# A change to a kernel

A Trainium2 kernel in raw Bass. Each change is traced through the code before it is run; then its result is given, and at the end why.

## The inputs

From the reference program:

~~~python
D_MODEL = 1024
BATCH = 1
SEQ = 1024
DEPTH = 1
N_MEM = 256
HEAD_DIM = 64
N_DIL_HEADS = 8
N_FOX_HEADS = 8
DIL_WIDTH = N_DIL_HEADS * HEAD_DIM
FOX_WIDTH = N_FOX_HEADS * HEAD_DIM
MIX_WIDTH = DIL_WIDTH + FOX_WIDTH
IN_WIDTH = 3 * DIL_WIDTH + 3 * FOX_WIDTH + N_FOX_HEADS
DIL_CONFIGS = ((128, 1), (512, 4), (2048, 16))
BLOCK = 128
N_XATTN_HEADS = 4
XATTN_HEAD_DIM = D_MODEL // N_XATTN_HEADS
D_FF = 4 * D_MODEL
EPS = 1e-6
NEG = -1e30
kernel_name = "hybrid_dilated_fox_block"
_drawn_inputs = setup_inputs
def setup_inputs(seed: int = 0) -> dict:
    key = jax.random.key(seed)
    ks = jax.random.split(key, 16)
    f32 = jnp.float32
    def w(k, shape):
        return jax.random.normal(k, shape, f32) * shape[0] ** -0.5
    def gain(k):
        return 1.0 + 0.05 * jax.random.normal(k, (D_MODEL,), f32)
    return {
        "x": jax.random.normal(ks[0], (BATCH, SEQ, D_MODEL), f32),
        "mem": jax.random.normal(ks[1], (BATCH, N_MEM, D_MODEL), f32),
        "g_mix": gain(ks[2]),
        "w_in": w(ks[3], (D_MODEL, IN_WIDTH)),
        "b_forget": 0.1 * jax.random.normal(ks[4], (N_FOX_HEADS,), f32),
        "w_out": w(ks[5], (MIX_WIDTH, D_MODEL)),
        "g_xattn": gain(ks[6]),
        "g_mem": gain(ks[7]),
        "w_xq": w(ks[8], (D_MODEL, N_XATTN_HEADS * XATTN_HEAD_DIM)),
        "w_xk": w(ks[9], (D_MODEL, N_XATTN_HEADS * XATTN_HEAD_DIM)),
        "w_xv": w(ks[10], (D_MODEL, N_XATTN_HEADS * XATTN_HEAD_DIM)),
        "w_xo": w(ks[11], (N_XATTN_HEADS * XATTN_HEAD_DIM, D_MODEL)),
        "g_mlp": gain(ks[12]),
        "w_up": w(ks[13], (D_MODEL, D_FF)),
        "w_down": w(ks[14], (D_FF, D_MODEL)),
        "g_final": gain(ks[15]),
    }
def setup_inputs(seed=0):
    import zlib
    import numpy as np
    out = dict(_drawn_inputs(seed))
    spreads = {}
    factors = {'b_forget': 2.707, 'g_xattn': 8.0, 'g_mem': 7.854, 'g_mlp': 6.335}
    for name, (base, spread) in spreads.items():
        noise = np.random.default_rng([zlib.crc32(name.encode()), seed]).standard_normal(out[name].shape)
        drawn = base * np.exp(spread * noise) if base else spread * noise
        out[name] = __import__('jax').numpy.asarray(drawn.astype(out[name].dtype))
    for name, factor in factors.items():
        out[name] = (out[name] * factor).astype(out[name].dtype)
    return out
~~~

## The kernel

This version passes the check below. Parts that the changes do not touch are left out, as marked.

~~~python
import math
from contextlib import ExitStack
import numpy as np
import concourse.bass as bass
from concourse import mybir
P = 128
T = 1024
D = 1024
KT = D // P
TT = T // P
HALF = 512
N_MEM = 256
MT = N_MEM // P
HEAD = 64
PAIRS = 8
STEPS = 16
QB = T // P
# ... lines 18 to 25 left out
V_, Q_, K_, GATE_ = range(4)
PAIR_TILES = ((V_, 0), (V_, 1), (Q_, 0), (K_, 0), (Q_, 1), (K_, 1))
FIRST_TILES = ((V_, 0), (Q_, 0), (K_, 0), (GATE_, 0), (GATE_, 1), (V_, 1), (Q_, 1), (K_, 1))
PRODUCTS = 3 * KT
KEY_BLOCKS = (1, 2, 3, 8, 1, 8, 2, 7, 4, 7, 3, 6, 4, 6, 5, 5)
STEP = tuple((KEY_BLOCKS[:u].count(n), n - 1) for u, n in enumerate(KEY_BLOCKS))
S_BLOCKS = 11
def gaps():
    room = []
    for u in range(STEPS):
        n, n1 = KEY_BLOCKS[u], KEY_BLOCKS[(u + 1) % STEPS]
        first = 1.0 + 0.1 * n
        room += [first, max(0.2, 2.5 + 0.25 * n1 - 0.1 * n - first)]
    return room
def pair_steps(has_next):
    room = gaps()
# ... lines 42 to 47 stand in the diff
        order.append(("T", u))
        if u in VT_STEPS and has_next:
# ... lines 50 to 55 stand in the diff
                j, r0 = divmod(done, PRODUCTS)
# ... lines 57 to 63 stand in the diff
                    order.append(("Y", 2 * Y_STEPS.index(u) + part))
                elif u > Y_STEPS[-1] and part == 0:
                    upto = round(EARLY_PRODUCTS * (u - Y_STEPS[-1]) / (STEPS - 1 - Y_STEPS[-1]))
                    while early < upto:
                        t, r0 = divmod(early, Y_PRODUCTS)
                        r1 = min(Y_PRODUCTS, r0 + upto - early)
                        order.append(("P", t, r0, r1))
                        early += r1 - r0
            if part == 0:
                order.append(("PV", u))
    return order
X_STEPS = [("S", 0), ("S", 1), ("N", 0), ("S", 2), ("N", 1), ("Q",), ("N", 2),
           ("T", 0), ("T", 1), ("S", 3), ("S", 4), ("N", 3),
           ("T", 2), ("O", 0, 0), ("N", 4), ("S", 5),
           ("T", 3), ("O", 0, 1), ("N", 5), ("S", 6),
           ("T", 4), ("O", 1, 0), ("N", 6), ("S", 7),
           ("T", 5), ("O", 1, 1), ("N", 7),
           ("T", 6), ("O", 2, 0), ("T", 7), ("O", 2, 1), ("O", 3, 0), ("O", 3, 1)]
# ... lines 82 to 86 left out
def hybrid_layer(nc, x, mem, g_mix, w_in, b_forget, w_out, g_xattn, g_mem, w_xq, w_xk, w_xv, w_xo,
# ... lines 88 to 95 left out
    w_in_k, w_out_k, w_xq_k, w_xk_k, w_xv_k, w_xo_k, w_up_k = map(
        k_rows, (w_in, w_out, w_xq, w_xk, w_xv, w_xo, w_up))
    bias_rows = nc.dram_tensor("bias_rows", (2 * PAIRS, 8, T), f32).ap()
    base = 16 * KB + 448
    def at(name, shape, dt, kb):
        return nc.alloc_sbuf_tensor_at(name, shape, dt, offset=base + int(kb * KB))
    act_hi = at("act_hi", [P, KT, T], f32r, 0)
    act_lo = at("act_lo", [P, KT, T], f32r, 32)
    X = at("X", [P, TT, D], f32, 64)
# ... lines 105 to 120 left out
    w_hi = [at(f"w_hi{i}", [P, 1024], f32r, kb) for i, kb in enumerate(slot_kb)]
    w_lo = [at(f"w_lo{i}", [P, 1024], f32r, kb + 4) for i, kb in enumerate(slot_kb)]
    raw = [at(f"raw{i}", [P, 1024], f32, 122 + 4 * i) for i in range(2)]
    sets = [[134 + 32 * a + 16 * h for h in range(2)] for a in range(2)]
    qhl = [[at(f"qhl{a}{h}", [P, T], f32r, sets[a][h]) for h in range(2)] for a in range(2)]
    khh = [[at(f"khh{a}{h}", [P, T], f32r, sets[a][h] + 4) for h in range(2)] for a in range(2)]
    qb_ = [[at(f"qb{a}{h}", [HEAD + 4, T], f32r, sets[a][h] + 8) for h in range(2)] for a in range(2)]
    klb = [[at(f"klb{a}{h}", [HEAD + 4, T], f32r, sets[a][h] + 12) for h in range(2)] for a in range(2)]
    V = [at(f"V{a}", [P, TT, P], f32, kb) for a, kb in enumerate((198, 118))]
    vT = at("vT", [P, T], f32, 114)
    S = at("S", [P, S_BLOCKS * P], f32, 202)
# ... lines 132 to 137 stand in the diff
    gate_z = at("gate_z", [8, T], f32, 190)
    gate_e = at("gate_e", [8, T], f32, 194)
    cum = at("cum", [8, T], f32, 202)
    cum_hi = at("cum_hi", [8, T], f32r, 166)
    cum_lo = at("cum_lo", [8, T], f32r, 170)
    a_hn = [at(f"a_hn{i}", [P, D], f32, 166 + 4 * i) for i in range(2)]
    a_gain = at("a_gain", [P, D], f32, 174)
# ... lines 145 to 155 left out
    qx = at("qx", [P, KT, T], f32, 158)
# ... lines 157 to 159 left out
    a_hi = at("a_hi", [P, 4, T], f32r, 174)
    a_lo = at("a_lo", [P, 4, T], f32r, 190)
    f_hn = [at(f"f_hn{i}", [P, D], f32, 106 + 4 * i) for i in range(2)]
    f_gain = at("f_gain", [P, D], f32, 114)
    with ExitStack() as ctx:
        def sem(name):
            return ctx.enter_context(nc.semaphore(name))
        psS = [ctx.enter_context(nc.psum_tensor(f"psS{i}", [P, 1024], f32)) for i in range(2)]
        psG = [ctx.enter_context(nc.psum_tensor(f"psG{i}", [P, HALF], f32)) for i in range(2)]
# ... lines 169 to 172 left out
        bias_stored = sem("bias_stored")
        gain_loaded = [sem(f"gain_loaded{i}") for i in range(5)]
        x_loaded = [sem(f"x_loaded{i}") for i in range(TT)]
# ... lines 176 to 181 stand in the diff
        gate_hi_done = sem("gate_hi_done")
        gate_lo_done = sem("gate_lo_done")
        gate_act = sem("gate_act")
# ... lines 185 to 188 left out
        hi_done = sem("hi_done")
        lo_done = sem("lo_done")
        tile_done = sem("tile_done")
# ... lines 192 to 213 left out
        n_tr = sem("n_tr")
# ... lines 215 to 228 left out
        PRO_TILES = len(FIRST_TILES)
        B_TILES = PRO_TILES + 7 * len(PAIR_TILES)
        def S_of(u):
            n = KEY_BLOCKS[u % STEPS]
            first = 0 if u % 2 == 0 else S_BLOCKS - n
# ... lines 234 to 240 stand in the diff
        def pair_slot(par, chunk):
            return (3 * (1 - par) + chunk) % 2
        OUT_SLOTS = (3, 4, 5, 6, 0, 1, 2, 7)
        XO_SLOTS = (3, 4, 2, 1, 0, 5, 6, 7)
        X_SLOTS = (3, 4)
        MLP_SLOTS = XO_SLOTS
# ... lines 247 to 249 left out
        def raw_of(m):
            if m < 8:
                i = (0, 0, 0, 0, 1, 0, 1, 0)[m]
                return i, (1, 2, 3, 4, 1, 5, 2, 6)[m]
            return m % 2, m // 2 + (3 if m % 2 == 0 else -1)
        N_M, N_C, N_X, N_F = TT, TT + MT, 2 * TT + MT, 3 * TT + MT
        C_OUT, C_XK, C_XV, C_XQ, C_XO, C_MLP = 0, 8, 16, 24, 32, 40
# ... lines 257 to 272 left out
        def pair_cols(w, p, j):
            c = (p // 4) * 3 * HALF + {V_: 2, Q_: 0, K_: 1}[j] * HALF + (p % 4) * P
            return w[:, :, c:c + P]
        @block.sync
        def _(sp):
            def gain(i, dst, g):
                sp.dma_start(dst[:], g.rearrange("(a d) -> a d", a=1).to_broadcast([P, D])).then_inc(gain_loaded[i], 16)
            def raw_pair(p, j, col=None):
                src = w_in_k[:, :, bass.ds(col, P)] if col is not None else pair_cols(w_in_k, p, j)
                if not isinstance(p, int) or 3 * p + j:
                    sp.wait_ge(lo_done, p * 3 + j)
                    sp.sem_inc(raw_gate, 1)
                sp.dma_start(raw[0][:].rearrange("p (k n) -> p k n", n=P), src).then_inc(rawB, 16)
            def bias(heads, par):
                for h, head in enumerate(heads):
                    for side, dst in ((0, qb_), (1, klb)):
                        rows4 = bias_rows[bass.ds(head, 1), 4 * side:4 * side + 4, :].rearrange("o r n -> (o r) n")
                        sp.dma_start(dst[par][h][HEAD:HEAD + 4, :].bitcast(f32), rows4).then_inc(bias_loaded[par], 16)
            def raw_block(m, i, src, shape):
                sp.wait_ge(lo_done, m + (B_BLOCKS - 1))
                sp.dma_start(shape(raw[i]), src).then_inc(rawC[i], 16)
            for t in range(TT):
                if t == 1:
                    gain(0, a_gain, g_mix)
                    sp.dma_start(ident[:], ident_c).then_inc(consts_loaded, 16)
# ... lines 298 to 310 stand in the diff
            for j in range(2):
                raw_pair(1, j)
            sp.wait_ge(gate_dve, 7)
            for r, src in ((4, cum_hi[:].bitcast(f32)), (5, cum_lo[:].bitcast(f32)), (2, gate_z[:]), (3, gate_e[:])):
                sp.dma_start(bias_rows[PAIRS:2 * PAIRS, r, :], src).then_inc(cum_stored, 16)
            sp.wait_ge(cum_stored, 64)
            def pair_loads(it, p, par):
# ... lines 318 to 324 left out
                bias(heads, 1 - par)
                raw_pair(p + 1, K_, k_col)
                if not static:
                    raw_pair(p + 2, V_, v_col)
                    raw_pair(p + 2, Q_, ((p + 2) // 4) * 1024 + (p + 2) * P)
                    if par == 1:
                        sp.wait_ge(max_done, p * 16 + 16)
                        sp.dma_start(mask[:], masks_c[bass.ds(turn, 1), :, :].rearrange("o p n -> (o p) n")).then_inc(mask_loaded, 16)
            with sp.Fori(0, 3) as it:
                for par in range(2):
                    pair_loads(it, it * 2 + par, par)
# ... lines 336 to 342 left out
            def out_block(m):
                if m == 4:
                    sp.wait_ge(pv_done, PAIRS * STEPS)
                else:
                    before = max([n for n in range(m) if raw_of(n)[0] == raw_of(m)[0]], default=-1)
                    sp.wait_ge(lo_done, B_BLOCKS + before + 1)
                sp.dma_start(rows(raw[raw_of(m)[0]]), two_rows(w_out_k, m // 4, m % 4)).then_inc(rawC[raw_of(m)[0]], 16)
            out_block(0)
            for t in range(TT):
                sp.wait_ge(yt_done, 2 * t + 2)
                sp.dma_start(X[:, t, 0:LAST_COL], x_t[t][:, 0:LAST_COL]).then_inc(x_loaded[t], 16)
# ... lines 354 to 357 left out
            for i in range(2):
                sp.wait_ge(yt_done, 2 * TT + i + 1)
                for t in range(4 * i, 4 * i + 4):
                    sp.dma_start(X[:, t, LAST_COL:D], x_t[t][:, LAST_COL:D]).then_inc(x_rest[i], 16)
# ... lines 362 to 372 left out
            for m in range(8):
                raw_block(C_XO + m, m % 2, two_rows(w_xo_k, m // 4, m % 4), rows)
                if m == 5:
                    sp.wait_ge(tile_done, G_XO)
# ... lines 377 to 383 left out
            sp.wait_ge(tile_done, G_MLP + (GROUPS - 1) * MLP_TILES + 8)
# ... lines 385 to 391 left out
        def _(pe):
# ... lines 393 to 401 left out
            def proj(j, chunk, half, r0, r1, slots):
                for r in range(r0, r1):
                    k, part = divmod(r, 3)
                    hi, lo = col_block(*slots[chunk], k)
                    mh = act_hi[:, k, half * HALF:(half + 1) * HALF]
                    ml = act_lo[:, k, half * HALF:(half + 1) * HALF]
                    a, b = ((hi, mh), (hi, ml), (lo, mh))[part]
                    mm = nc.tensor.matmul(psG[j % 2][:], a, b, start=(r == 0), stop=(r == 23))
                    if r == 23:
                        mm.then_inc(tile_done, 1)
            def scores(par, h, qb, u):
                n = (qb + 1) * P
                rows_q = slice(qb * P, (qb + 1) * P)
                for c in range(0, n, HALF):
                    dst = psS[u % 2][:, c:min(n, c + HALF)]
                    keys = slice(c, min(n, c + HALF))
                    nc.tensor.matmul(dst, qhl[par][h][:, rows_q], khh[par][h][:, keys], start=True, stop=False)
                    mm = nc.tensor.matmul(dst, qb_[par][h][:, rows_q], klb[par][h][:, keys], start=False, stop=True)
# ... lines 420 to 425 left out
            def norm_tr(n, src):
                pe.wait_ge(n_hn, n + 1)
                if n >= 2:
                    pe.wait_ge(n_lo, n - 1)
                for k in range(KT):
                    mm = nc.tensor.transpose(psS[n % 2][:, k * P:(k + 1) * P], src[:, k * P:(k + 1) * P], ident[:])
                mm.then_inc(n_tr, 1)
            pe.wait_ge(consts_loaded, 16)
            for t in range(TT // 2):
                norm_tr(t, a_hn[t % 2])
            slots = [(w_hi[0], w_lo[0]), (w_hi[1], w_lo[1]), first_k, (gate_hi, gate_lo)]
            for j, (chunk, half) in enumerate(FIRST_TILES):
# ... lines 438 to 441 left out
                if j < 3:
                    pe.wait_ge(lo_done, j + 1)
                if j == 3:
                    pe.wait_ge(gate_lo_done, 1)
# ... lines 446 to 454 stand in the diff
            pe.wait_ge(tile_out, PRO_TILES - 1)
            scores(0, 0, 0, 0)
            def out_product(t, r):
                k, part = divmod(r, 3)
                tok, cs = slice(t * P, (t + 1) * P), slice((k % 2) * HALF, (k % 2 + 1) * HALF)
                hi, lo = w_hi[OUT_SLOTS[k // 2]][:, cs], w_lo[OUT_SLOTS[k // 2]][:, cs]
                a, b = ((act_hi, hi), (act_hi, lo), (act_lo, hi))[part]
                return nc.tensor.matmul(psG[t % 2][:], a[:, k, tok], b, start=(r == 0), stop=(r == PRODUCTS - 1))
            def early_products(t, r0, r1):
                for r in range(r0, r1):
                    if r == 0:
                        pe.wait_ge(y_lo, 2 * TT - 1 + t)
                    if t == 0 and r % 6 == 0:
                        pe.wait_ge(lo_done, B_BLOCKS + C_OUT + r // 6 + 1)
                    out_product(t, r)
            def pair_pe(p, par, has_next):
                for ev in pair_steps(has_next):
                    kind, u = ev[0], ev[1]
                    h, qb = STEP[u % STEPS]
                    if kind == "T":
# ... lines 475 to 478 left out
                    elif kind == "QK":
                        if u >= 2:
                            pe.wait_ge(pT_done, p * 16 + (u - 1))
                        if u == STEPS:
                            pe.wait_ge(tile_out, body_tile(p, 3))
                            pe.wait_ge(bias_loaded[1 - par], bias_count(p, par))
                            scores(1 - par, 0, 0, u)
# ... lines 486 to 511 left out
                    elif kind == "G":
                        j, r0, r1 = ev[1:]
                        chunk, half = PAIR_TILES[j]
                        if r0 == 0:
                            pe.wait_ge(tile_out, body_tile(p, j - 2))
                            if half == 0:
                                pe.wait_ge(lo_done, p * 3 + (3 + chunk + 1))
                        slot = pair_slot(par, chunk)
# ... lines 520 to 547 left out
            def residual_product(g0, block0, w_slots, n0, hn, halves, before):
                for half in halves:
                    for t in range(TT):
                        g = g0 + half * TT + t
                        before(half, t)
                        if t == 0:
                            pe.wait_ge(lo_done, B_BLOCKS + block0 + 4 * half + 4)
                        pe.wait_ge(tile_out, g - 1)
                        token_tile(psG[g % 2], t, w_slots[4 * half:4 * half + 4]).then_inc(tile_done, 1)
# ... lines 557 to 567 left out
            for t in range(TT):
# ... lines 569 to 576 left out
                mm.then_inc(tile_done, 1)
# ... lines 578 to 589 left out
            with pe.Fori(0, 4) as c:
                for i in range(2):
                    pe.wait_ge(lo_done, c * 2 + (B_BLOCKS + C_XK + i + 1))
                    pe.wait_ge(tile_out, c * 2 + (G_XK + i - 1))
                    mem_chunk(G_XK + i, X_SLOTS[i]).then_inc(tile_done, 1)
            last_norm_trs(N_C, c_hn)
            def xv_step(c, i, last):
                if not last:
                    pe.wait_ge(lo_done, c * 2 + (B_BLOCKS + C_XV + i + 2))
                    if not (isinstance(c, int) and c == 0 and i == 0):
                        pe.wait_ge(tile_out, c * 4 + (G_XV + 2 * i - 1))
                    mem_chunk(1 - i, X_SLOTS[1 - i]).then_inc(tile_done, 1)
# ... lines 602 to 604 left out
                mm.then_inc(tile_done, 1)
            pe.wait_ge(lo_done, B_BLOCKS + C_XV + 1)
            pe.wait_ge(tile_out, G_XV)
            mem_chunk(0, X_SLOTS[0]).then_inc(tile_done, 1)
# ... lines 609 to 614 left out
            def q_tile(i, half, bank):
                tok = slice(half * HALF, (half + 1) * HALF)
                split_products(psG[bank][:], [(*col_block(w_hi[X_SLOTS[i]], w_lo[X_SLOTS[i]], k), act_hi[:, k, tok], act_lo[:, k, tok])
                                              for k in range(KT)]).then_inc(tile_done, 1)
            with pe.Fori(0, 3) as c:
                for i in range(2):
                    pe.wait_ge(lo_done, c * 2 + (B_BLOCKS + C_XQ + i + 1))
# ... lines 622 to 624 left out
            for n, (i, half) in enumerate(Q_LAST[:3]):
                pe.wait_ge(lo_done, B_BLOCKS + C_XQ + 7 + i)
# ... lines 627 to 646 left out
            def x_outputs(q, part):
                pe.wait_ge(sx_pT, 2 * q + 2)
                for h in (2 * part, 2 * part + 1):
# ... lines 650 to 656 left out
                    mm.then_inc(tile_done, 1)
# ... lines 658 to 668 left out
            def mlp_group(g):
                for j in range(8):
                    half, c = divmod(j, 4)
                    first = isinstance(g, int)
                    if half == 0:
                        pe.wait_ge(lo_done, g * 8 + (B_BLOCKS + C_MLP + c + 1))
# ... lines 675 to 678 left out
                    split_products(psG[j % 2][:], [(*col_block(w_hi[MLP_SLOTS[c]], w_lo[MLP_SLOTS[c]], k), act_hi[:, k, tok], act_lo[:, k, tok])
                                                   for k in range(KT)]).then_inc(tile_done, 1)
                    if first and j == 1:
                        last_norm_trs(N_X, x_hn)
                for t in range(TT):
                    for half in range(2):
                        j = 8 + 2 * t + half
                        cs = slice(half * HALF, (half + 1) * HALF)
                        if t == 0 and half == 0:
                            pe.wait_ge(lo_done, g * 8 + (B_BLOCKS + C_MLP + 8))
                        pe.wait_ge(tile_out, g * MLP_TILES + (G_MLP + j - 1))
                        tok = slice(t * P, (t + 1) * P)
                        split_products(psG[half][:], [(a_hi[:, c, tok], a_lo[:, c, tok], w_hi[MLP_SLOTS[4 + c]][:, cs], w_lo[MLP_SLOTS[4 + c]][:, cs])
                                                      for c in range(4)]).then_inc(tile_done, 1)
# ... lines 693 to 696 left out
        def _(act):
            def split_hi(dst, src, sem_, *waits):
                for s_, v in waits:
                    act.wait_ge(s_, v)
                nc.scalar.activation(dst, src, ACT.Copy).then_inc(sem_, 1)
            def sq(n, src, *waits):
# ... lines 703 to 706 left out
                nc.scalar.activation(psO[:].rearrange("p a n -> p (a n)"), src, ACT.Square, accum_out=sum_sq[:, n % 2:n % 2 + 1]).then_inc(n_sq, 1)
            def root(n):
                i = slice(n % 2, n % 2 + 1)
                act.wait_ge(n_var, n + 1)
                nc.scalar.activation(std[:, i], var[:, i], ACT.Sqrt).then_inc(n_std, 1)
            def norm_hi(n, dst):
                act.wait_ge(n_tr, n + 1)
                nc.scalar.activation(dst, psS[n % 2][:].rearrange("p (k t) -> p k t", t=P), ACT.Copy).then_inc(n_hi, 1)
            def act_tile(t):
                return act_hi[:, :, t * P:(t + 1) * P]
# ... lines 717 to 728 stand in the diff
                for h in range(2):
                    src = psG[j % 2][h * HEAD:(h + 1) * HEAD, :]
                    places = (qhl[a][h][0:HEAD, tok], qb_[a][h][0:HEAD, tok]) if chunk == Q_ else \
                             (khh[a][h][0:HEAD, tok], khh[a][h][HEAD:P, tok])
                    for dst in places:
                        e = nc.scalar.activation(dst, src, ACT.Copy, scale=1.0 / math.sqrt(HEAD) if chunk == Q_ else 1.0)
                e.then_inc(qk_hi, 1)
            for j, (chunk, half) in enumerate(FIRST_TILES):
                if chunk in (Q_, K_) and j < PRO_TILES - 1:
                    act.wait_ge(tile_done, j + 1)
                    qk_hi_out(j, chunk, half, 0)
                if chunk == V_ and half == 1:
                    act.wait_ge(tile_out, 5)
                    nc.scalar.activation(gate_e[:], gate_z[:], ACT.Abs).then_inc(gate_act, 1)
                    act.wait_ge(gate_act, 1)
                    nc.scalar.activation(gate_e[:], gate_e[:], ACT.Exp, scale=-1.0).then_inc(gate_act, 1)
# ... lines 745 to 751 stand in the diff
                                     accum_out=row_sum[:, u % 2:u % 2 + 1]).then_inc(exp_done, 1)
            exp_step(0, 1)
            act.wait_ge(cum_stored, 64)
            def block_hi(m, slot, value=None, i=None):
                if m is not None:
                    i, n = raw_of(m)
                    value = 16 * n
                act.wait_ge(rawC[i], value)
                nc.scalar.activation(w_hi[slot][:], raw[i][:], ACT.Copy).then_inc(hi_done, 1)
            def y_hi_out(e):
                act.wait_ge(yt_done, e + 1)
                src, k, tok = y_part(e)
                nc.scalar.activation(act_hi[:, k, tok], src, ACT.Copy).then_inc(y_hi, 1)
            def pair_act(p, par, has_next, splits):
                for ev in pair_steps(has_next):
                    kind, u = ev[0], ev[1]
                    if kind == "T":
# ... lines 769 to 778 left out
                    elif kind == "last":
                        act.wait_ge(tile_done, body_tile(p, -1))
                        qk_hi_out(LAST, *PAIR_TILES[LAST], par)
                    elif kind == "tile" and PAIR_TILES[u][0] != V_ and u != LAST:
                        act.wait_ge(tile_done, body_tile(p, u))
                        qk_hi_out(u, *PAIR_TILES[u], 1 - par)
# ... lines 785 to 791 stand in the diff
            pair_act(6, 0, True, False)
            pair_act(7, 1, False, False)
            for e in (2 * TT, 2 * TT + 1):
# ... lines 795 to 798 left out
            root(N_M)
            sq(N_M + 1, m_in[:], (m_loaded[1], 16))
            root(N_M + 1)
            for t in range(MT):
                norm_hi(N_M + t, mT_hi[:, :, t * P:(t + 1) * P])
            def residual_norm_act(g0, n0, extra, tiles=TT):
                for t in range(TT):
                    n = n0 + t
                    if t < tiles:
                        sq(n, X[:, t, :], (tile_out, g0 + TT + t + 1))
                        root(n)
                    if t >= 2:
                        norm_hi(n - 2, act_tile(t - 2))
                    extra(t)
            def last_norm_his(n0):
                for t in (TT - 2, TT - 1):
                    norm_hi(n0 + t, act_tile(t))
            def extra_c(t):
                if t in (2, 3):
                    block_hi(C_XK + t - 2, X_SLOTS[t - 2])
            residual_norm_act(G_OUT, N_C, extra_c, TT - 1)
            def xk_his(c):
                for i in range(2):
                    act.wait_ge(tile_done, c * 2 + (G_XK + i + 1))
                    block_hi(None, X_SLOTS[i], c * 16 + 16 * raw_of(C_XK + 2 + i)[1], i)
            xk_his(0)
            sq(N_C + TT - 1, X[:, TT - 1, :], (tile_out, G_OUT + 2 * TT))
            root(N_C + TT - 1)
# ... lines 827 to 829 left out
            with act.Fori(0, 4) as c:
                for i in range(2):
                    act.wait_ge(tile_done, c * 4 + (G_XV + 2 * i + 1))
                    block_hi(None, X_SLOTS[i], c * 16 + 16 * raw_of(C_XV + 2 + i)[1], i)
            with act.Fori(0, 3) as c:
                for i in range(2):
                    act.wait_ge(tile_done, c * 4 + (G_XQ + 2 * i + 2))
                    block_hi(None, X_SLOTS[i], c * 16 + 16 * raw_of(C_XQ + 2 + i)[1], i)
            act.wait_ge(tile_done, G_XQ + 15)
# ... lines 839 to 845 left out
            def x_pT(t):
                q = t // 2
                if t % 2 == 0 and q >= 2:
                    act.wait_ge(tile_done, G_PV + X_HEADS * (q - 1))
# ... lines 850 to 852 left out
            def x_out(q, part):
                for h in (2 * part, 2 * part + 1):
                    g = G_PV + X_HEADS * q + h
                    act.wait_ge(tile_done, g + 1)
                    nc.scalar.activation(act_hi[:, 2 * h:2 * h + 2, q * 256:(q + 1) * 256],
                                         psG[g % 2][:].rearrange("p (j t) -> p j t", j=2), ACT.Copy).then_inc(hi_out, 1)
            for ev in X_STEPS:
# ... lines 860 to 865 left out
                elif ev[0] == "Q":
                    act.wait_ge(tile_done, G_XQ + 16)
# ... lines 868 to 871 left out
            for m in range(4, 8):
                if m == 4:
                    act.wait_ge(tile_done, G_XO)
# ... lines 875 to 879 left out
            def mlp_group(g, first, last):
                for j in range(8):
                    half, c = divmod(j, 4)
                    act.wait_ge(tile_done, g * MLP_TILES + (G_MLP + j + 1))
# ... lines 884 to 893 left out
                    if half == 1 and not last and not first:
                        block_hi(None, MLP_SLOTS[c], g * 64 + 16 * raw_of(C_MLP + 8 + c)[1], c % 2)
                if first:
                    for c in range(4):
                        block_hi(C_MLP + 8 + c, MLP_SLOTS[c])
# ... lines 899 to 902 left out
            for t in range(TT):
                n = N_F + t
                sq(n, X[:, t, :], (tile_out, G_MLP + (GROUPS - 1) * MLP_TILES + 8 + 2 * t + 2))
                root(n)
        @block.vector
        def _(dve):
            def lo_part(dst, src, hi, sem_):
                nc.vector.tensor_tensor(dst, src, hi.bitcast(f32), ALU.subtract).then_inc(sem_, 1)
            def norm_var(n):
                i = slice(n % 2, n % 2 + 1)
                dve.wait_ge(n_sq, n + 1)
                nc.vector.tensor_scalar(var[:, i], sum_sq[:, i], 1.0 / D, EPS, ALU.mult, ALU.add).then_inc(n_var, 1)
            def norm_scale(n, src, dst, gain_t, *waits):
                i = slice(n % 2, n % 2 + 1)
                dve.wait_ge(n_std, n + 1)
                nc.vector.reciprocal(rstd0[:, i], std[:, i]).then_inc(n_chain, 1)
                dve.wait_ge(n_chain, 4 * n + 1)
                nc.vector.scalar_tensor_tensor(newt[:, 0, i], rstd0[:, i], rstd0[:, i], var[:, i], ALU.mult, ALU.mult).then_inc(n_chain, 1)
                dve.wait_ge(n_chain, 4 * n + 2)
                nc.vector.tensor_scalar(newt[:, 1, i], newt[:, 0, i], -0.5, 1.5, ALU.mult, ALU.add).then_inc(n_chain, 1)
                dve.wait_ge(n_chain, 4 * n + 3)
                nc.vector.tensor_tensor(rstd[:, i], rstd0[:, i], newt[:, 1, i], ALU.mult).then_inc(n_chain, 1)
                dve.wait_ge(n_chain, 4 * n + 4)
                for s_, v in waits:
                    dve.wait_ge(s_, v)
                nc.vector.scalar_tensor_tensor(dst[:], src, rstd[:, i], gain_t[:], ALU.mult, ALU.mult).then_inc(n_hn, 1)
            def norm_lo(n, dst_lo, dst_hi):
                dve.wait_ge(n_hi, n + 1)
# ... lines 931 to 954 stand in the diff
                tok = slice(half * HALF, (half + 1) * HALF)
                if chunk == V_:
                    nc.vector.tensor_copy(vT[:, tok], psG[j % 2][:]).then_inc(tile_out, 1)
                else:
                    dve.wait_ge(qk_hi, hi_count)
                    for h in range(2):
                        src = psG[j % 2][h * HEAD:(h + 1) * HEAD, :]
                        if chunk == Q_:
                            e = nc.vector.scalar_tensor_tensor(qhl[a][h][HEAD:P, tok], src, 1.0 / math.sqrt(HEAD),
                                                               qhl[a][h][0:HEAD, tok].bitcast(f32), ALU.mult, ALU.subtract)
                        else:
                            e = nc.vector.tensor_tensor(klb[a][h][0:HEAD, tok], src, khh[a][h][0:HEAD, tok].bitcast(f32),
                                                        ALU.subtract)
                    e.then_inc(tile_out, 1)
            def v_out(i, a, region):
                nc.vector.tensor_copy(V[a][:, 4 * i:4 * i + 4, :],
                                      psS[region][:, HALF:2 * HALF].rearrange("p (b d) -> p b d", d=P)).then_inc(vt_out, 1)
            dve.wait_ge(b_loaded, 16)
            for j, (chunk, half) in enumerate(FIRST_TILES):
                if j == PRO_TILES - 1:
                    break
                dve.wait_ge(tile_done, j + 1)
                if chunk == GATE_:
                    nc.vector.tensor_scalar(gate_z[:, half * HALF:(half + 1) * HALF], psG[j % 2][0:8, :], b_col[:], None,
                                            ALU.add).then_inc(tile_out, 1)
# ... lines 980 to 986 stand in the diff
                    dve.wait_ge(gate_dve, 1)
                    dve.wait_ge(gate_act, 3)
                    nc.vector.tensor_tensor(gate_z[:], gate_z[:], gate_e[:], ALU.add).then_inc(gate_dve, 1)
# ... lines 990 to 998 left out
            def max_step(u, value):
# ... lines 1000 to 1002 left out
                nc.vector.tensor_tensor_reduce(out=S_of(u), in0=psS[u % 2][:, 0:n], in1=mask[:, T - n:T], scale=-1.0,
# ... lines 1004 to 1011 left out
            def y_split(e):
                dve.wait_ge(y_hi, e + 1)
                src, k, tok = y_part(e)
                lo_part(act_lo[:, k, tok], src, act_hi[:, k, tok], y_lo)
            def pair_dve(it, p, par, has_next, splits):
                for ev in pair_steps(has_next):
                    kind, u = ev[0], ev[1]
                    h, qb = STEP[u % STEPS]
                    if kind == "QK":
                        if u == STEPS and splits and par == 1:
                            dve.wait_ge(mask_loaded, it * 16 + 32)
                        max_step(u, p * 16 + (u + 1))
                    elif kind == "PV":
# ... lines 1025 to 1029 left out
                        dst = X[:, qb, bass.ds(p * P + h * HEAD, HEAD)]
                        nc.vector.tensor_scalar(dst, psO[:, u % 2, 0:HEAD], row_inv[:, i], None,
                                                ALU.mult).then_inc(o_out, 1)
                    elif kind == "tile":
                        chunk, half = PAIR_TILES[u]
                        dve.wait_ge(tile_done, body_tile(p, u))
                        if u != LAST:
                            tile_rest(u, chunk, half, 1 - par, p * 4 + (4 + QK_COUNT.get(u, 0)))
                    elif kind == "Y":
                        y_split(u)
                    elif kind == "last":
                        dve.wait_ge(tile_done, body_tile(p, -1))
                        tile_rest(LAST, *PAIR_TILES[LAST], par, p * 4 + 4)
                    elif kind == "VT":
                        dve.wait_ge(vt_done, p * 2 + (u + 3))
                        v_out(u, 1 - par, 0)
                    elif kind == "T" and not has_next and u in OUT_STEPS:
                        m = OUT_STEPS.index(u)
# ... lines 1048 to 1054 stand in the diff
            pair_dve(3, 6, 0, True, False)
            pair_dve(3, 7, 1, False, False)
            def add_residual(g, t, half):
                dve.wait_ge(tile_done, g + 1)
                cs = slice(half * HALF, (half + 1) * HALF)
                nc.vector.tensor_tensor(X[:, t, cs], X[:, t, cs], psG[g % 2][:], ALU.add).then_inc(tile_out, 1)
            for e in (2 * TT, 2 * TT + 1):
                y_split(e)
            for t in range(1, TT):
# ... lines 1064 to 1067 left out
                if t == 6:
                    norm_var(N_M)
                    norm_scale(N_M, m_in[:], c_hn[0], m_gain, (gain_loaded[2], 16))
            dve.wait_ge(x_loaded[TT - 1], 32)
            add_residual(G_OUT + TT - 1, TT - 1, 0)
            norm_var(N_M + 1)
            norm_scale(N_M + 1, m_in[:], c_hn[1], m_gain, (gain_loaded[2], 16))
            for t in range(MT):
                norm_lo(N_M + t, mT_lo[:, :, t * P:(t + 1) * P], mT_hi[:, :, t * P:(t + 1) * P])
            def residual_norm_dve(g0, n0, hn, gain_t, gain_sem, extra, tiles=TT):
                for t in range(TT):
# ... lines 1079 to 1082 left out
                    if t < tiles:
                        norm_var(n)
                    if t >= 2:
                        norm_lo(n - 2, act_tile(act_lo, t - 2), act_tile(act_hi, t - 2))
                    if t < tiles:
                        norm_scale(n, X[:, t, :], hn[n % 2], gain_t, (gain_sem, 16), (n_tr, n - 1))
                    extra(t)
            def last_norm_los(n0):
                for t in (TT - 2, TT - 1):
                    norm_lo(n0 + t, act_tile(act_lo, t), act_tile(act_hi, t))
            def extra_c(t):
                if t in (2, 3):
                    later_lo(C_XK + t - 2, X_SLOTS[t - 2])
            residual_norm_dve(G_OUT, N_C, c_hn, c_gain, gain_loaded[1], extra_c, TT - 1)
            def xk_out(c):
                for i in range(2):
# ... lines 1099 to 1105 stand in the diff
            norm_scale(n, X[:, TT - 1, :], c_hn[n % 2], c_gain, (gain_loaded[1], 16), (n_tr, n - 1))
            with dve.Fori(1, 4) as c:
# ... lines 1108 to 1114 stand in the diff
                dve.wait_ge(tile_done, c * 4 + (G_XV + 2 * i + (2 if last else 3)))
                nc.vector.tensor_copy(vx[:, :, bass.ds(c * 256 + i * P, P)],
                                      psO[:, i, 0:N_MEM].rearrange("p (b d) -> p b d", d=P)).then_inc(tile_out, 1)
            dve.wait_ge(tile_done, G_XV + 1)
# ... lines 1119 to 1124 left out
            def q_out(n, chunk, half, bank):
                dve.wait_ge(tile_done, n + (G_XQ + 1))
                nc.vector.tensor_scalar(qx[:, bass.ds(chunk, 1), half * HALF:(half + 1) * HALF].rearrange("p o n -> p (o n)"),
                                        psG[bank][:], 1.0 / math.sqrt(D // X_HEADS), None, ALU.mult).then_inc(tile_out, 1)
            with dve.Fori(0, 3) as c:
# ... lines 1130 to 1136 stand in the diff
            def x_row_max(t):
                dve.wait_ge(sx_done, t + 1)
                nc.vector.tensor_reduce(x_max[:, t % 3, :], psX[t % 3].rearrange("p (h n) -> p h n", n=N_MEM),
                                        AX.X, ALU.max).then_inc(sx_max, 1)
# ... lines 1141 to 1149 left out
            def x_out_lo(q, part):
                for h in (2 * part, 2 * part + 1):
# ... lines 1152 to 1154 left out
                    lo_part(act_lo[:, 2 * h:2 * h + 2, tok], psG[g % 2][:].rearrange("p (j t) -> p j t", j=2),
                            act_hi[:, 2 * h:2 * h + 2, tok], tile_out)
# ... lines 1157 to 1173 left out
            def extra_x(t):
                if t in (2, 3, 4, 5):
                    later_lo(C_MLP + t - 2, MLP_SLOTS[t - 2])
            residual_norm_dve(G_XO, N_X, x_hn, x_gain, gain_loaded[3], extra_x)
            def mlp_group(g, first, last):
                for j in range(8):
# ... lines 1180 to 1184 left out
                    lo_part(a_lo[:, c, cs], r_ff[:, j % 2, :], a_hi[:, c, cs], tile_out)
                    if first and j == 1:
                        last_norm_los(N_X)
# ... lines 1188 to 1196 stand in the diff
                        cs = slice(half * HALF, (half + 1) * HALF)
                        nc.vector.tensor_tensor(X[:, t, cs], X[:, t, cs], psG[half][:], ALU.add).then_inc(tile_out, 1)
                    if first and 1 <= t <= 4:
                        later_lo(C_MLP + 7 + t, MLP_SLOTS[t - 1])
                    if last:
                        final_norm(t)
            def final_norm(t):
                norm_var(N_F + t)
                if t:
                    final_scale(t - 1)
            def final_scale(t):
# ... lines 1208 to 1210 left out
                norm_scale(n, X[:, t, :], f_hn[n % 2], f_gain, (gain_loaded[4], 16))
# ... lines 1212 to 1218 left out
def _shape_constants():
    ident = np.eye(P, dtype=np.float32)
    delta = (T - P) + np.arange(P)[:, None] - np.arange(T)[None, :]
# ... lines 1222 to 1225 left out
    bias = np.zeros((2 * PAIRS, 8, T), np.float32)
    bias[:, (0, 1, 6, 7), :] = 1.0
    alibi = (slopes[:, None] * np.arange(T)[None, :]).astype(np.float32)
    bias[:PAIRS, 2], bias[:PAIRS, 4] = -alibi, alibi
    return {"ident": ident, "masks": np.stack([dilated, dilated, causal, causal]), "bias": bias}
def kernel(**inputs):
# ... lines 1232 to 1235 left out
    for name in _INS:
        a = np.ascontiguousarray(inputs[name])
        arrays[f"in_{name}_dram"] = a
        args.append(nc.dram_tensor(f"in_{name}_dram", a.shape, mybir.dt.from_np(a.dtype), kind="ExternalInput").ap())
    for name, a in _shape_constants().items():
        arrays[f"const_{name}_dram"] = a
        args.append(nc.dram_tensor(f"const_{name}_dram", a.shape, mybir.dt.from_np(a.dtype), kind="ExternalInput").ap())
    args.append(nc.dram_tensor("out_0_dram", (1, T, D), mybir.dt.float32, kind="ExternalOutput").ap())
# ... lines 1244 to 1246 left out
~~~

## The check

Each version is built for the chip and then run in the instruction-level simulator with its race detector on. The run must end, and the outputs must be finite and agree with the reference within bounds. A version can fail by a data race, a semaphore race, a deadlock, NaN or inf, wrong values, a read of memory that it has not written, or a refusal by the build. The simulator fills memory that was never written with NaN and refuses most reads of bytes that still belong to an earlier tile.

## Change 1, to the kernel above

~~~diff
--- before.py
+++ after.py
@@ -42,6 +42,7 @@
     total = PRODUCTS * len(PAIR_TILES) if has_next else 0
     order = []
     done = early = 0
+    complete = None
     for u in range(STEPS):
         if u + 1 < STEPS or has_next:
             order.append(("QK", u + 1))
@@ -50,6 +51,9 @@
             order.append(("VT", VT_STEPS.index(u)))
         if u == 0:
             order.append(("last", len(PAIR_TILES) - 1))
+        if complete is not None:
+            order.append(("tile", complete))
+            complete = None
         for part in range(2):
             upto = round(total * sum(room[:2 * u + part + 1]) / sum(room))
             while done < upto:
@@ -57,7 +61,7 @@
                 r1 = min(PRODUCTS, r0 + upto - done)
                 order.append(("G", j, r0, r1))
                 if r1 == PRODUCTS:
-                    order.append(("tile", j))
+                    complete = j
                 done += r1 - r0
             if not has_next:
                 if u in Y_STEPS:
@@ -132,6 +136,7 @@
     pT = at("pT", [P, T], f32, 126)
     mask = at("mask", [P, T], f32, 130)
     first_k = (at("first_k_hi", [P, 1024], f32r, 118), at("first_k_lo", [P, 1024], f32r, 126))
+    raw_first = [at(f"raw_first{i}", [P, 1024], f32, 198 + 4 * i) for i in range(2)]
     gate_raw = at("gate_raw", [P, 1024], f32, 178)
     gate_hi = at("gate_hi", [P, 1024], f32r, 182)
     gate_lo = at("gate_lo", [P, 1024], f32r, 186)
@@ -176,6 +181,7 @@
         x_rest = [sem(f"x_rest{i}") for i in range(2)]
         m_loaded = [sem(f"m_loaded{i}") for i in range(MT)]
         rawB = sem("rawB_loaded")
+        raw_first_loaded = [sem(f"raw_first_loaded{i}") for i in range(2)]
         rawC = [sem(f"rawC_loaded{i}") for i in range(2)]
         gate_zeroed = sem("gate_zeroed")
         gate_loaded = sem("gate_loaded")
@@ -234,7 +240,7 @@
             return S[:, first * P:(first + n) * P]
         QK_COUNT = {j: n + 1 for n, j in enumerate(j for j, (chunk, _) in enumerate(PAIR_TILES) if chunk != V_)}
         LAST = len(PAIR_TILES) - 1
-        SPLIT_AT = {("T", 2): 1, ("tile", 1): 2, ("tile", 4): 3}
+        SPLIT_AT = {("T", 2): 1, ("PV", 6): 2, ("PV", 13): 3}
         B_BLOCKS = 3 * PAIRS
         def body_tile(p, j):
             return p * len(PAIR_TILES) + (PRO_TILES + j + 1)
@@ -298,13 +304,13 @@
                 sp.dma_start(X[:, t, :], x_t[t]).then_inc(x_loaded[t], 16)
                 if t == 3:
                     raw_pair(0, 0)
+            for i in range(2):
+                sp.dma_start(raw_first[i][:].rearrange("p (k n) -> p k n", n=P), pair_cols(w_in_k, 0, i + 1)).then_inc(raw_first_loaded[i], 16)
             sp.dma_start(b_col[:], b_forget.rearrange("(h a) -> h a", a=1)).then_inc(b_loaded, 16)
             sp.wait_ge(gate_zeroed, 1)
             sp.dma_start(gate_raw[:].rearrange("p (k n) -> p k n", n=P)[:, :, 0:8],
                          w_in_k[:, :, GATE_COL:GATE_COL + 8]).then_inc(gate_loaded, 16)
-            raw_pair(0, 1)
             sp.dma_start(bias_rows, bias_c).then_inc(bias_stored, 16)
-            raw_pair(0, 2)
             sp.dma_start(mask[:], masks_c[0]).then_inc(mask_loaded, 16)
             sp.wait_ge(bias_stored, 16)
             bias((0, 1), 0)
@@ -446,9 +452,8 @@
                 if j >= 2:
                     pe.wait_ge(tile_out, j - 1)
                 proj(j, chunk, half, 0, PRODUCTS, slots)
-                if j < 2:
-                    norm_tr(TT // 2 + 2 * j, a_hn[0])
-                    norm_tr(TT // 2 + 2 * j + 1, a_hn[1])
+                for t in ((4, 5), (6,), (7,), ())[min(j, 3)]:
+                    norm_tr(t, a_hn[t % 2])
             for i in range(2):
                 v_transposes(i, i)
             pe.wait_ge(bias_loaded[0], 64)
@@ -717,12 +722,14 @@
             for t in range(TT + 2):
                 if t < TT:
                     sq(t, X[:, t, :], (x_loaded[t], 16))
-                if 1 <= t <= TT:
-                    root(t - 1)
+                    root(t)
                 if t >= 2:
                     norm_hi(t - 2, act_tile(t - 2))
-                if t in (4, 5, 6):
-                    split_hi((w_hi[0], w_hi[1], first_k[0])[t - 4][:], raw[0][:], hi_done, (rawB, 16 * (t - 3)))
+                if t == 4:
+                    split_hi(w_hi[0][:], raw[0][:], hi_done, (rawB, 16))
+                if t in (5, 6):
+                    i = t - 5
+                    split_hi((w_hi[1], first_k[0])[i][:], raw_first[i][:], hi_done, (raw_first_loaded[i], 16))
             split_hi(gate_hi[:], gate_raw[:], gate_hi_done, (gate_loaded, 16))
             def qk_hi_out(j, chunk, half, a):
                 tok = slice(half * HALF, (half + 1) * HALF)
@@ -745,7 +752,7 @@
                     act.wait_ge(gate_act, 2)
                     nc.scalar.activation(gate_e[:], gate_e[:], ACT.Ln, bias=1.0).then_inc(gate_act, 1)
                 if chunk == Q_ and half == 1:
-                    split_hi(w_hi[1][:], raw[0][:], hi_done, (rawB, 64))
+                    split_hi(w_hi[1][:], raw[0][:], hi_done, (rawB, 32))
             def exp_step(u, value):
                 act.wait_ge(max_done, value)
                 nc.scalar.activation(S_of(u), S_of(u), ACT.Exp, bias=row_max[:, u % 2:u % 2 + 1], scale=-1.0,
@@ -785,7 +792,7 @@
                     ahead = SPLIT_AT.get((kind, u))
                     if ahead and has_next and (splits or ahead < 3):
                         act.wait_ge(tile_done, body_tile(p, {1: -1, 2: 1, 3: 4}[ahead]))
-                        split_hi(w_hi[pair_slot(par, ahead)][:], raw[0][:], hi_done, (rawB, p * 48 + 16 * (3 + ahead + 1)))
+                        split_hi(w_hi[pair_slot(par, ahead)][:], raw[0][:], hi_done, (rawB, p * 48 + 16 * (ahead + 2)))
             with act.Fori(0, 3) as it:
                 for par in range(2):
                     pair_act(it * 2 + par, par, True, True)
@@ -931,24 +938,27 @@
                 lo_part(dst_lo, psS[n % 2][:].rearrange("p (k t) -> p k t", t=P), dst_hi, n_lo)
             def act_tile(a, t):
                 return a[:, :, t * P:(t + 1) * P]
-            def block_lo(n, slot, raw_slot, places=None):
+            def block_lo(n, slot, src, places=None):
                 dve.wait_ge(hi_done, n + 1)
                 hi, lo = places or (w_hi[slot], w_lo[slot])
-                lo_part(lo[:], raw[raw_slot][:], hi[:], lo_done)
+                lo_part(lo[:], src[:], hi[:], lo_done)
             def later_lo(m, slot):
-                block_lo(B_BLOCKS + m, slot, raw_of(m)[0])
+                block_lo(B_BLOCKS + m, slot, raw[raw_of(m)[0]])
             nc.vector.memset(gate_raw[:], 0.0).then_inc(gate_zeroed, 1)
             for t in range(TT + 2):
                 if t < TT:
                     norm_var(t)
-                if 1 <= t <= TT:
+                if t == 0:
+                    norm_scale(0, X[:, 0, :], a_hn[0], a_gain, (gain_loaded[0], 16))
+                if 2 <= t <= TT:
                     if t >= 3:
                         dve.wait_ge(n_tr, t - 2)
                     norm_scale(t - 1, X[:, t - 1, :], a_hn[(t - 1) % 2], a_gain, (gain_loaded[0], 16))
                 if t >= 2:
                     norm_lo(t - 2, act_tile(act_lo, t - 2), act_tile(act_hi, t - 2))
                 if t in (4, 5, 6):
-                    block_lo(t - 4, t - 4, 0, first_k if t == 6 else None)
+                    i = t - 4
+                    block_lo(i, i, (raw[0], *raw_first)[i], first_k if i == 2 else None)
             dve.wait_ge(gate_hi_done, 1)
             lo_part(gate_lo[:], gate_raw[:], gate_hi[:], gate_lo_done)
             def tile_rest(j, chunk, half, a, hi_count):
@@ -980,7 +990,7 @@
                 else:
                     tile_rest(j, chunk, half, 0, {1: 1, 2: 2, 6: 3, 7: 4}.get(j))
                 if j == 6:
-                    block_lo(3, 1, 0)
+                    block_lo(3, 1, raw[0])
                 if j == 5:
                     dve.wait_ge(gate_act, 1)
                     nc.vector.tensor_scalar(gate_z[:], gate_z[:], -1.0, 0.0, ALU.mult, ALU.max).then_inc(gate_dve, 1)
@@ -1048,7 +1058,7 @@
                         later_lo(C_OUT + m, OUT_SLOTS[m])
                     ahead = SPLIT_AT.get((kind, u))
                     if ahead and has_next and (splits or ahead < 3):
-                        block_lo(p * 3 + (3 + ahead), pair_slot(par, ahead), 0)
+                        block_lo(p * 3 + (3 + ahead), pair_slot(par, ahead), raw[0])
             with dve.Fori(0, 3) as it:
                 for par in range(2):
                     pair_dve(it, it * 2 + par, par, True, True)
@@ -1099,7 +1109,7 @@
                     dve.wait_ge(tile_done, c * 2 + (G_XK + i + 1))
                     nc.vector.tensor_copy(kx[:, bass.ds(c * 2 + i, 1), :].rearrange("p o n -> p (o n)"),
                                           psG[(G_XK + i) % 2][:, 0:N_MEM]).then_inc(tile_out, 1)
-                    block_lo(c * 2 + (B_BLOCKS + C_XK + 2 + i), X_SLOTS[i], i)
+                    block_lo(c * 2 + (B_BLOCKS + C_XK + 2 + i), X_SLOTS[i], raw[i])
             xk_out(0)
             n = N_C + TT - 1
             norm_var(n)
@@ -1108,7 +1118,7 @@
                 xk_out(c)
             last_norm_los(N_C)
             def xv_out(c, i, last):
-                block_lo(c * 2 + (B_BLOCKS + C_XV + 2 + i), X_SLOTS[i], i)
+                block_lo(c * 2 + (B_BLOCKS + C_XV + 2 + i), X_SLOTS[i], raw[i])
                 if not last:
                     dve.wait_ge(tile_done, c * 4 + (G_XV + 2 * i + 2))
                     nc.vector.tensor_copy(vxT[:, 1 - i, :], psG[1 - i][:, 0:N_MEM]).then_inc(tile_out, 1)
@@ -1130,7 +1140,7 @@
                 for i in range(2):
                     for half in range(2):
                         q_out(c * 4 + (2 * i + half), c * 2 + i, half, half)
-                    block_lo(c * 2 + (B_BLOCKS + C_XQ + 2 + i), X_SLOTS[i], i)
+                    block_lo(c * 2 + (B_BLOCKS + C_XQ + 2 + i), X_SLOTS[i], raw[i])
             for n, (i, half) in enumerate(Q_LAST[:3]):
                 q_out(12 + n, 6 + i, half, n % 2)
             later_lo(C_XO, XO_SLOTS[0])
@@ -1188,9 +1198,9 @@
                     if first and 2 <= j < 6:
                         later_lo(C_MLP + 2 + j, MLP_SLOTS[2 + j])
                     if half == 0 and not first:
-                        block_lo(g * 8 + (B_BLOCKS + C_MLP + 4 + c), MLP_SLOTS[4 + c], c % 2)
+                        block_lo(g * 8 + (B_BLOCKS + C_MLP + 4 + c), MLP_SLOTS[4 + c], raw[c % 2])
                     if half == 1 and not last and not first:
-                        block_lo(g * 8 + (B_BLOCKS + C_MLP + 8 + c), MLP_SLOTS[c], c % 2)
+                        block_lo(g * 8 + (B_BLOCKS + C_MLP + 8 + c), MLP_SLOTS[c], raw[c % 2])
                 for t in range(TT):
                     for half in range(2):
                         dve.wait_ge(tile_done, g * MLP_TILES + (G_MLP + 8 + 2 * t + half + 1))
~~~

### Trace

1. Hunks in diff order.
- `pair_steps`: `("tile", j)` is held in `complete` and emitted in the next step u.
- New SBUF `raw_first[0..1]`, 4 KiB each at kb 198 and 202; new semaphores `raw_first_loaded[0..1]`.
- `SPLIT_AT` keys move to `("PV", 6)` and `("PV", 13)`.
- SP: `raw_pair(0, 1)` and `raw_pair(0, 2)` go; two direct loads into `raw_first` come in.
- PE prologue: norm transposes are placed 4,5 after tile 0, 6 after tile 1, 7 after tile 2.
- ACT prologue: `root(t)` sits in trip t; two splits read `raw_first`.
- `rawB` thresholds become 32 and `p * 48 + 16 * (ahead + 2)`.
- DVE: `block_lo` takes a source tensor; `norm_scale(0)` moves to trip 0; the remaining `block_lo` call sites are renamed.

2. Does the delayed `tile` event lose or merge events? Step totals from `gaps()` accumulate to 2.9, 5.95, 10.15, 12.15, 16.55, 18.75, 22.8, 25.6, 29.45, 32.0, 35.7, 38.6, 42.2, 45.35, 48.6, 50.85. One tile is 50.85/6 = 8.475. Tiles 0 to 5 end in steps 2, 5, 7, 10, 13 and 15, so no two end in one step. Tile 5 ends at u = 15 and its event is never emitted. On DVE that event only did a wait because of `if u != LAST`, and its output is taken by `"last"`. Nothing is lost.

3. Do the moved splits wait on work that is still ahead? `("PV", 6)` waits for tile 1, which ended at step 5. `("PV", 13)` waits for tile 4, whose end at 42.375 lies in part 0 of step 13 (up to 42.2 + 1.6), and `order.append(("PV", u))` follows part 0. PE therefore has those products ahead of its own PV 13. Tile 3 (K) needs the second split and starts at 25.4, in step 7, after PV 6. These counts agree.

4. `rawB` count. `raw_pair(0, 0)` gives 16, `raw_pair(1, 0)` gives 32, `raw_pair(1, 1)` gives 48. The split before V of pair 1 waits for 32. For p = 0 and ahead = 1, `16 * (ahead + 2)` = 48. That is the old threshold less the two dropped loads of 16. Each later load still waits for `lo_done` p*3 + j, which covers the read of `raw[0]`. `raw_gate` receives two fewer increments; whoever reads it is not printed, so nothing is concluded there.

5. Who writes `raw_first` before it is read? SP issues each load with its own semaphore, ACT waits for `(raw_first_loaded[i], 16)`, and DVE reads after `hi_done`, which follows that ACT split. The semaphores are separate, so the DMA rule about two transfers filling one count does not bite. The bytes at 198 to 206 are shared with `V[0]`, `cum`, `S` and `a_lo`. Their writes on the printed lines come after the prologue splits. Buffers in the omitted allocation lines cannot be checked.

6. ACT and DVE norm chain with `root(t)` in trip t. Trip 0: ACT runs `sq(0)`, then root waits for n_var 1; DVE runs `norm_var(0)` and then `norm_scale(0)`, which waits for n_std 1. Trip 1: DVE runs `norm_var(1)` only. Trip 2: `norm_var(2)`, `norm_scale(1)`, `norm_lo(0)`. Scales run for n = 0, then 1 to 7 in trips 2 to 8, so `n_chain` thresholds 4n + 1 to 4n + 4 keep their order. Is `std[:, t%2]` overwritten too soon? `root(t)` waits for n_var t + 1, raised by `norm_var(t)`, which DVE issues after `norm_scale(t - 2)` has passed its `n_chain` wait on the reciprocal. That reuse is ordered.

7. Now the PE order against those loops. `norm_tr(n)` waits for n_hn n + 1 and n_lo n - 1. PE does transposes 0 to 3, so n_tr = 4. DVE trips 2 to 4 keep up: trip 4 does `norm_scale(3)`, `norm_lo(2)` and `block_lo(0)`, giving lo_done = 1. Trip 5 does `norm_scale(4)`, `norm_lo(3)` and the second split, giving lo_done = 2.

8. Tile j = 0: `pe.wait_ge(lo_done, 1)` is met. The omitted lines before it may wait for token halves; n_lo 4 is available from trip 5. After `proj`, `norm_tr(4)` uses n_hn 5. ACT trip 6 then does `norm_hi(4)` on n_tr 5. DVE trip 6 does `norm_scale(5)` (n_hn 6), `norm_lo(4)` (n_lo 5) and the K split (lo_done 3). `norm_tr(5)` follows, so n_tr = 6.

9. Tile j = 1: lo_done 2 is met and there is no `tile_out` wait, since `if j >= 2`. Afterwards the tuple entry at index 1 is `(6,)`, so `norm_tr(6)` runs with n_hn 7 from DVE trip 7 and n_lo 5. Now n_tr = 7. DVE trip 7 does `norm_lo(5)`; trip 8 passes n_tr 6, does `norm_scale(7)` (n_hn 8) and `norm_lo(6)`, which ACT's `norm_hi(6)` on n_tr 7 allows.

10. Tile j = 2: lo_done 3 is met, then `if j >= 2: pe.wait_ge(tile_out, j - 1)` asks for tile_out 1. Which instruction raises it? It is DVE's evacuation of tile 0, `nc.vector.tensor_copy(vT[:, tok], psG[j % 2][:]).then_inc(tile_out, 1)`, called in the `FIRST_TILES` loop. That loop stands after the whole norm loop on DVE's queue.

11. Can DVE leave the norm loop? Trip 9 runs `norm_lo(7)`, which does `dve.wait_ge(n_hi, n + 1)` for 8. ACT raises the eighth n_hi in trip 9 with `norm_hi(7)`, which does `act.wait_ge(n_tr, n + 1)`, again for 8. PE raises the eighth n_tr with `norm_tr(7)`, now the index-2 entry `(7,)`, run after `proj` of j = 2. So PE at j = 2 waits for tile_out 1, DVE waits for n_hi 8, ACT waits for n_tr 8, and PE alone can give that. The cycle is closed.

12. Is there an escape? n_tr is incremented only in `norm_tr`. Every printed `tile_out` increment is a DVE instruction later in its queue. The Trainium skill gives each engine its own instruction stream, synchronised only through semaphores; VectorE and ScalarE queues are strict FIFO, so neither passes its blocked wait to reach later work. The removed form did transposes 6 and 7 after j = 1, before the first `tile_out` wait, so n_tr reached 8 without any evacuation.

13. Remaining places. The renamed `block_lo` calls pass `raw[i]`, `raw[0]`, `raw[c % 2]` or, in `later_lo`, `raw[raw_of(m)[0]]`, the same buffers as the old indices. `block_lo(i, i, (raw[0], *raw_first)[i], ...)` picks `raw[0]`, `raw_first[0]`, `raw_first[1]`, matching ACT's sources. Copy and subtract on f32 SBUF tiles keep their earlier operand kinds.

14. Weighing: the counts, the new buffer and the norm reuse hold on the printed lines. The cycle of step 11 does not depend on timing, because three in-order queues each wait for the next, in the prologue before any output. No earlier fault was found. The forecast is that the run stops with PE, ACT and DVE waiting on each other.

Verdict before the run: it deadlocks (chance of passing: 3 in 100).

### Result

The version deadlocked.

~~~text
DeadlockException: Deadlock detected!
simulate(): machine quiescent with 54 timeline(s) still parked — deadlock:
  core 0 I-177: parked on SemWait { wait: SyncWait { sync_type: semaphore, id: 136, ant_name: Some("lo_done"), wait_mode: sem_ge_imm, wait_value: Some(4), wait_reg: None }, receive_overhead_ns: 0 }
  core 0 I-5251: parked on SemWait { wait: SyncWait { sync_type: semaphore, id: 160, ant_name: Some("n_tr"), wait_mode: sem_ge_imm, wait_value: Some(8), wait_reg: None }, receive_overhead_ns: 8 }
  core 0 I-6525: parked on SemWait { wait: SyncWait { sync_type: semaphore, id: 161, ant_name: Some("n_hi"), wait_mode: sem_ge_imm, wait_value: Some(8), wait_reg: None }, receive_overhead_ns: 7 }
[cut]
~~~

## Trying a fix

Steps 10 to 12 found this cycle. The message shows the `n_tr` 8 wait of `norm_hi(7)` and the `n_hi` 8 wait of `norm_lo(7)`. The `lo_done` 4 wait is likely SP's `raw_pair(1, 1)`. PE's `tile_out` line is cut. `norm_tr(7)` must precede tile 2's wait.

~~~diff
--- before.py
+++ after.py
@@ -453,5 +453,5 @@
                     pe.wait_ge(tile_out, j - 1)
                 proj(j, chunk, half, 0, PRODUCTS, slots)
-                for t in ((4, 5), (6,), (7,), ())[min(j, 3)]:
+                for t in ((4, 5), (6, 7), (), ())[min(j, 3)]:
                     norm_tr(t, a_hn[t % 2])
             for i in range(2):
~~~

After tile 1, `norm_tr(7)` needs `n_hn` 8 from `norm_scale(7)`, which needs only `n_tr` 6, and `n_lo` 6 from `norm_lo(5)`. Neither needs a `tile_out`, so `n_tr` reaches 8 and both norm loops end. No count or buffer changes. What the deadlock may have hidden is the delayed `tile` event against the left-out `VT_STEPS`, a reader of `raw_gate`, or an unseen overlap with `raw_first`. Those are the remaining risk, and smaller than the likelihood of a pass. Chance of passing: 86 in 100.

The patched version passed the check.

The pass confirms that PE's order closed the cycle (not run on a chip). The patch cures it by putting `norm_tr(7)` back after tile 1. PE's order of transposes is then the one before the change, and all the other hunks stay. "must precede tile 2's wait" is too strong: evacuating tile 0 on DVE before `norm_lo(7)` could also break the cycle, untested. "needs only `n_tr` 6" is false too: `norm_scale` also does `dve.wait_ge(n_std, n + 1)`. The `lo_done` reading is an inference: the message names no engine, but the printed `raw_pair(1, 1)` waits for p * 3 + j = 4. The forecast's risks rest on left-out lines.

## Why change 1 failed

The deciding rule comes from the code: queues keep order, and each wait's only supplier stands behind another wait of the cycle. Before the change, PE ran the last two transposes after j = 1, ahead of its first `tile_out` wait, which protected these lines. The hang page of the Trainium skill lists unsatisfiable semaphore waits as a cause of hangs, so a chip would hang too (not run).

The trace in hindsight. The forecast was right. Step 11 decided it, with steps 9 and 10 supplying n_tr = 7 and the `tile_out` wait. Steps 2 and 3 misplace two tile edges because they skip the rounding in `upto`. At the end of step 12 it is round(144 * 42.2 / 50.85) = 120, so tile 4 ends in step 12, not 13. At the end of step 7 it is 72, so tile 3 starts in step 8, not 7. Their conclusions stand: no two tiles end in one step, and both moved splits still follow the tile they wait for. The failing run also settles step 8's doubt about omitted waits: ACT had passed seven transposes, so no hidden wait stopped PE earlier. Steps 4 and 5 rest partly on omitted lines, the reader of `raw_gate` and some allocations. The patched version leaves the `raw_first`, `rawB` and `raw_gate` code and the delayed `tile` event as the change made them, and it passed, so the check found no fault there.

To carry over. When a step moves behind a wait on one engine, find what raises that wait's count: if its only supplier must first pass a wait that needs the moved step, directly or through other engines, the waits form a cycle.
